# A change to a kernel

A Trainium2 kernel in raw Bass for eight cores. Each change is traced through the code before it is run; then its result is given, and at the end why.

## The inputs

From the reference program:

~~~python
D_MODEL = 1024
BATCH = 2
SEQ = 8192
DEPTH = 2
N_MEM = 256
D_A = D_MODEL // 2
D_B = D_MODEL // 2
A_KERNEL = 31
B_KERNEL = 3
D_EVEN_IN = 2 * D_A + 3 * D_B
CHUNK = 128
C_GROUPS = 8
D_C = D_MODEL
C_GROUP_DIM = D_C // C_GROUPS
XA_HEADS = 4
XA_HEAD_DIM = D_MODEL // XA_HEADS
D_FF = ((8 * D_MODEL // 3 + 255) // 256) * 256
N_EVEN = (DEPTH + 1) // 2
N_ODD = DEPTH // 2
RMS_EPS = 1e-6
LN_EPS = 1e-5
kernel_name = 'hybrid_conv_sgu_memxattn_encoder'
def setup_inputs(seed: int = 0) -> dict:
    key = jax.random.key(seed)
    ks = iter(jax.random.split(key, 40))
    def nrm(shape, scale):
        return jax.random.normal(next(ks), shape, jnp.float32) * scale
    def gain(shape):
        return 1.0 + 0.1 * jax.random.normal(next(ks), shape, jnp.float32)
    D = D_MODEL
    return {
        'x': nrm((BATCH, SEQ, D), 1.0),
        'mem': nrm((BATCH, N_MEM, D), 1.0),
        'g_mix': gain((DEPTH, D)),
        'g_xattn': gain((DEPTH, D)),
        'g_mem': gain((DEPTH, D)),
        'g_ffn': gain((DEPTH, D)),
        'g_final': gain((D,)),
        'ev_w_in': nrm((N_EVEN, D, D_EVEN_IN), D ** -0.5),
        'ev_a_conv_w': nrm((N_EVEN, A_KERNEL, D_A), A_KERNEL ** -0.5),
        'ev_a_conv_b': nrm((N_EVEN, D_A), 0.02),
        'ev_a_ln_g': gain((N_EVEN, D_A)),
        'ev_a_ln_b': nrm((N_EVEN, D_A), 0.02),
        'ev_b_conv_w': nrm((N_EVEN, B_KERNEL, D_B), B_KERNEL ** -0.5),
        'ev_b_conv_b': nrm((N_EVEN, D_B), 0.02),
        'ev_w_out': nrm((N_EVEN, D_A + D_B, D), (D_A + D_B) ** -0.5),
        'od_w_in': nrm((N_ODD, D, 2 * D_C), D ** -0.5),
        'od_c_ln_g': gain((N_ODD, D_C)),
        'od_c_ln_b': nrm((N_ODD, D_C), 0.02),
        'od_w_s': nrm((N_ODD, C_GROUPS, CHUNK, CHUNK), CHUNK ** -0.5),
        'od_b_s': gain((N_ODD, C_GROUPS, CHUNK)),
        'od_w_out': nrm((N_ODD, D_C, D), D_C ** -0.5),
        'xa_w_q': nrm((DEPTH, D, D), D ** -0.5),
        'xa_w_k': nrm((DEPTH, D, D), D ** -0.5),
        'xa_w_v': nrm((DEPTH, D, D), D ** -0.5),
        'xa_w_o': nrm((DEPTH, D, D), D ** -0.5),
        'ffn_w_gate': nrm((DEPTH, D, D_FF), D ** -0.5),
        'ffn_w_up': nrm((DEPTH, D, D_FF), D ** -0.5),
        'ffn_w_down': nrm((DEPTH, D_FF, D), D_FF ** -0.5),
    }
~~~

## The kernel

This version passes the check below. Parts that the changes do not touch are left out, as marked.

~~~python
import numpy as np
import concourse.bass as bass
import concourse.mybir as mybir
from concourse.bass_utils import run_bass_kernel_spmd
F32 = mybir.dt.float32
BF16 = mybir.dt.bfloat16
AF = mybir.ActivationFunctionType
ALU = mybir.AluOpType
NCORES = 8
D = 1024
KC = 8
SEQ = 8192
TCORE = 2048
TH = 1024
NHALF = 2
TT = 512
NTT = TH // TT
HALO = 16
XROWS = TH + 2 * HALO
DFF = 2816
FC = DFF // 128
NMEM = 256
NS = 4
WSLOT = 4096
RMS_EPS = 1e-6
# ... lines 26 to 28 left out
V_GMIX, V_GXA, V_GMEM, V_GFFN, V_GFIN = 0, 16, 32, 48, 64
V_CAW, V_CAB, V_LAG, V_LAB, V_CBW, V_CBB, V_LCG, V_LCB, NV = 72, 196, 200, 204, 208, 220, 224, 232, 240
# ... lines 31 to 38 left out
class Ring:
    def __init__(self, items):
        self.items = items
        self.i = 0
    def next(self):
        it = self.items[self.i % len(self.items)]
        self.i += 1
        return it
class Prog:
# ... lines 48 to 51 left out
        self.final_dma = set()
    def add(self, eng, fn, reads=(), writes=(), dma=None):
        o = Op()
        o.eng, o.fn, o.dma, o.need_inc, o.idx, o.dma_val = eng, fn, dma, False, None, None
# ... lines 56 to 93 left out
    def emit(self, nc, block, esem, dsem):
        def make(name):
            ops = self.streams[name]
            def body(e):
                waited = {}
                for o in ops:
                    need = {}
                    for d in o.deps:
                        if d.dma is not None:
                            key, val, h = ("d", d.dma), d.dma_val, dsem[d.dma]
                        else:
                            key, val, h = ("e", d.eng, d.idx[0]), d.idx[1], esem[(d.eng, d.idx[0])]
                        if need.get(key, (0, None))[0] < val:
                            need[key] = (val, h)
                    for key, (val, h) in need.items():
                        if key[0] == "e":
                            later = [k for k in waited if k[0] == "e" and k[1] == key[1] and k[2] > key[2]]
                            if later:
                                continue
                        if waited.get(key, 0) < val:
                            e.wait_ge(h, val)
                            waited[key] = val
                    ins = o.fn(e)
                    if o.dma is not None:
                        ins.then_inc(dsem[o.dma], 16)
                    elif o.need_inc:
                        ins.then_inc(esem[(name, o.idx[0])], 1)
# ... lines 121 to 129 left out
class Buf:
    __slots__ = ("t", "slot", "dma")
    def __init__(self, t, slot, dma=None):
        self.t = t
        self.slot = slot
        self.dma = dma
class Builder:
    def __init__(self):
        self.nc = bass.Bass("TRN2", target_bir_lowering=False)
        self.P = Prog()
        self.off = SB_BASE
# ... lines 141 to 147 left out
        self.xb = {}
        self._declare_dram()
        self._alloc()
    def sb(self, name, shape, dtype):
        sz = 4 if dtype == F32 else 2
        n = 1
        for s in shape[1:]:
            n *= s
        off = (self.off + 31) // 32 * 32
        t = self.nc.alloc_sbuf_tensor_at(name, list(shape), dtype, offset=off)
        self.off = off + n * sz
        assert self.off <= SB_LIMIT, (name, self.off)
        return t
    def _declare_dram(self):
# ... lines 162 to 172 stand in the diff
        self.od_w_out = din("od_w_out", [D, D])
        self.xa_w = {n: din("xa_w_" + n, [2, D, D]) for n in "qkvo"}
# ... lines 175 to 186 stand in the diff
        self.hTh_s = [S(f"hTh{k}") for k in range(KC)]
        self.nTh = self.sb("nTh", [128, KC, 2 * HALO], BF16)
        self.nTh_s = [S(f"nTh{k}") for k in range(KC)]
        self.ident = self.sb("ident", [128, 128], F32)
        self.ident_s = S("ident")
        self.ones = self.sb("ones", [128, 128], BF16)
        self.ones_s = S("ones")
        self.vec = self.sb("vec", [128, NV], F32)
        self.vec_s = S("vec")
        self.diagA = self.sb("diagA", [128, 4, 31, 128], BF16)
        self.diagA_s = S("diagA")
        self.diagB = self.sb("diagB", [128, 4, 3, 128], BF16)
        self.diagB_s = S("diagB")
        self.w_sT = self.sb("w_sT", [128, 8, 128], BF16)
# ... lines 201 to 213 stand in the diff
        self.small_s = S("small")
        self.epsc = self.sb("epsc", [128, 2], F32)
        self.epsc_s = S("epsc")
        u0 = self.off
        self.y = self.sb("y", [128, KC, TH], BF16)
# ... lines 219 to 229 stand in the diff
        self.a_ext_s = [S(f"a_ext{j}") for j in range(4)]
        self.ac = self.sb("ac", [128, 4, TT], F32)
        self.ac_s = [S(f"ac{j}") for j in range(4)]
        self.acb = self.sb("acb", [128, 4, TT], BF16)
# ... lines 234 to 248 stand in the diff
        self.oT = self.sb("oT", [128, KC, TH], BF16)
        self.oT_s = [[S(f"oT{k}_{t}") for t in range(NTT)] for k in range(KC)]
        self.pT = Ring([Buf(self.sb(f"pT{i}", [128, 2, TT], BF16), S(f"pT{i}")) for i in range(2)])
        self.kT = self.sb("kT", [128, KC, NMEM], BF16)
        self.kT_s = [S(f"kT{m}") for m in range(KC)]
        self.vv = self.sb("vv", [128, 2, D], BF16)
        self.vv_s = [S(f"vv{m}") for m in range(2)]
        u_end = max(u_end, self.off)
# ... lines 257 to 267 stand in the diff
        self.ps = [nc.alloc_psum_tensor(f"ps{i}", [128, TT], F32) for i in range(8)]
        self.ps_s = [S(f"ps{i}") for i in range(8)]
    def bank(self):
        for _ in range(16):
            b = self.bank_i % 8
            self.bank_i += 1
            if b in self.reserved:
                continue
            sl = self.ps_s[b]
            if sl.w is not None and not sl.r:
                continue
            return b
        raise RuntimeError("no free PSUM bank")
    def push(self, key, fn, lag=2):
        self.dq.append((fn, key, self.tickc + lag))
    def tick(self, n=None):
        self.tickc += 1
        n = self.tick_n if n is None else n
        while n > 0 and self.dq and self.dq[0][2] <= self.tickc:
            self.dq.pop(0)[0]()
            n -= 1
    def want(self, key):
        while any(e[1] == key for e in self.dq):
            self.dq.pop(0)[0]()
# ... lines 292 to 300 left out
    def norm_job(self, key, src_k, src_s, n, gcol, dst_k, dst_s):
        P = self.P
        st = {"b": None, "cnt": 0, "r": None}
        def sq(k):
            if st["b"] is None:
                st["b"] = self.bank()
                self.reserved.add(st["b"])
            b = st["b"]
            ps = self.ps[b]
            first, last = st["cnt"] == 0, st["cnt"] == KC - 1
            st["cnt"] += 1
            q = self.sqr.next()
            P.add("act", lambda e: e.activation(out=q.t[:, 0:n], in_=src_k(k), func=AF.Square),
                  reads=[src_s[k]], writes=[q.slot])
            P.add("pe", lambda e: e.matmul(ps[:, 0:n], lhsT=self.ones[:, :], rhs=q.t[:, 0:n], start=first, stop=last),
                  reads=[q.slot, self.ones_s], writes=[self.ps_s[b]])
        def rstd():
            assert st["cnt"] == KC
            st["r"] = self.rstd_bc(st["b"], n, 1.0 / D, RMS_EPS)
            self.reserved.discard(st["b"])
        def scale(k):
            r = st["r"]
            P.add("dve", lambda e: e.scalar_tensor_tensor(out=dst_k(k), in0=src_k(k),
                                                          scalar=self.vec[:, gcol + k:gcol + k + 1],
                                                          in1=r.t[:, 0:n], op0=ALU.mult, op1=ALU.mult),
                  reads=[src_s[k], r.slot, self.vec_s], writes=[dst_s[k]])
# ... lines 327 to 345 stand in the diff
        ps = self.ps[b]
        np_ = len(pairs)
        def fn(e):
            ins = None
            for i, (l, r) in enumerate(pairs):
                ins = e.matmul(ps[:, 0:n], lhsT=l, rhs=r, start=(i == 0), stop=(i == np_ - 1))
            return ins
        o = self.P.add("pe", fn, reads=reads, writes=[self.ps_s[b]])
        self.tick()
        return o
    def ld(self, w2d, c0, cw, kc, after=()):
# ... lines 357 to 360 left out
        src = w2d[:, c0:c0 + cw].rearrange("(k p) c -> p k c", p=128)
        self.P.add("pool", lambda e: e.dma_start(out=view, in_=src), reads=list(after), writes=[self.wbuf_s[i]],
                   dma=f"w{i}")
        return view, self.wbuf_s[i]
    def rstd_bc(self, b, n, scale, eps, extra_sub=None):
        ps = self.ps[b]
# ... lines 367 to 385 left out
    def rsqrt_small(self, src, dst, tmp, scale, eps):
        ec = 0 if eps == RMS_EPS else 1
        self.P.add("act", lambda e: e.activation(out=tmp, in_=src, func=AF.Ln, scale=scale,
                                                 bias=self.epsc[:, ec:ec + 1]),
                   reads=[self.small_s, self.epsc_s], writes=[self.small_s])
        self.P.add("act", lambda e: e.activation(out=dst, in_=tmp, func=AF.Exp, scale=-0.5),
                   reads=[self.small_s], writes=[self.small_s])
    def linear(self, slab, slab_s, mloc, kc, rhs_k, rhs_s, n):
        b = self.bank()
        pairs = [(slab[:, k, mloc * 128:(mloc + 1) * 128], rhs_k(k)) for k in range(kc)]
# ... lines 396 to 409 stand in the diff
                m = s_ * (cw // 128) + ml
# ... lines 411 to 420 stand in the diff
            sl1 = self.ld(w2d, 512, 512, kc)
            block(sl0[0], sl0[1], 0, 512, 0)
            block(sl1[0], sl1[1], 1, 512, 0)
            block(sl0[0], sl0[1], 0, 512, 1)
            block(sl1[0], sl1[1], 1, 512, 1)
        else:
            for s_ in range(D // 128):
# ... lines 428 to 436 stand in the diff
        P.add("sp", lambda e: e.dma_start(out=self.vec[:, :], in_=self.vecs), writes=[self.vec_s], dma="vec")
        P.add("pool", lambda e: e.memset(self.ident[:, :], 0.0), writes=[self.ident_s])
        P.add("pool", lambda e: e.affine_select(out=self.ident[:, :], in_=self.ident[:, :], pattern=[[-1, 128]],
                                                compare_op=ALU.not_equal, fill=1.0, base=0, channel_multiplier=1),
              reads=[self.ident_s], writes=[self.ident_s])
        P.add("pool", lambda e: e.memset(self.ones[:, :], 1.0), writes=[self.ones_s])
        P.add("pool", lambda e: e.memset(self.epsc[:, 0:1], RMS_EPS), writes=[self.epsc_s])
# ... lines 444 to 474 stand in the diff
                                       start=True, stop=True),
              reads=[self.w_sT_s, self.ones_s], writes=[self.ps_s[b2]])
        for gl in range(4):
            g = half * 4 + gl
            P.add("dve", lambda e, g=g, gl=gl: e.scalar_tensor_tensor(
                out=self.sgb[:, g, :], in0=ps2[:, gl * 128:(gl + 1) * 128],
                scalar=self.vec[:, V_LCB + g:V_LCB + g + 1], in1=self.sgb[:, g, :], op0=ALU.mult, op1=ALU.add),
                reads=[self.ps_s[b2], self.vec_s, self.sgb_s], writes=[self.sgb_s])
    def setup_diag(self, js, with_b, after=()):
        P = self.P
        for j in js:
            for k0 in range(0, 31, 4):
                nk = min(4, 31 - k0)
                c0 = V_CAW + j * 31 + k0
                P.add("pool", lambda e, j=j, k0=k0, nk=nk, c0=c0: e.tensor_tensor(
# ... lines 490 to 492 left out
                    op=ALU.mult), reads=[self.ident_s, self.vec_s] + list(after), writes=[self.diagA_s])
        if with_b:
            for j in range(4):
                P.add("pool", lambda e, j=j: e.tensor_tensor(
                    out=self.diagB[:, j, :, :],
# ... lines 498 to 660 stand in the diff
        tiles = [(tt, TT) for tt in range(NTT)] + [(-1, 2 * HALO)]
        def rhs_of(tt):
            if tt >= 0:
                self.want(("n", tt))
                sl = slice(tt * TT, (tt + 1) * TT)
# ... lines 666 to 681 left out
        for tt, n in tiles:
# ... lines 683 to 703 left out
        for tt in range(NTT):
# ... lines 705 to 707 left out
            for j in range(4):
                b = self.bank()
                pairs = [(self.diagA[:, j, k, :], self.a_ext[:, j, tt * TT + k + 1:tt * TT + k + 1 + TT])
# ... lines 711 to 733 left out
            msq = self.t32.next()
            P.add("dve", lambda e, mean=mean, msq=msq: e.tensor_tensor(out=msq.t[:, :], in0=mean.t[:, :],
                                                                      in1=mean.t[:, :], op=ALU.mult),
                  reads=[mean.slot], writes=[msq.slot])
# ... lines 738 to 744 stand in the diff
                      reads=[self.ac_s[j], mean.slot], writes=[self.ac_s[j]])
                P.add("dve", lambda e, j=j, rstd=rstd: e.tensor_tensor(out=self.ac[:, j, :], in0=self.ac[:, j, :],
                                                                      in1=rstd.t[:, :], op=ALU.mult),
                      reads=[self.ac_s[j], rstd.slot], writes=[self.ac_s[j]])
                P.add("act", lambda e, j=j, sl=sl: e.activation(
                    out=self.y[:, j, sl], in_=self.ac[:, j, :], func=AF.Silu,
                    scale=self.vec[:, V_LAG + j:V_LAG + j + 1], bias=self.vec[:, V_LAB + j:V_LAB + j + 1]),
# ... lines 752 to 755 left out
        for tt, n in tiles:
            for j in range(4):
# ... lines 758 to 764 left out
                if tt >= 0:
                    c0 = 1 + tt * TT
# ... lines 767 to 775 left out
        for tt in range(NTT):
# ... lines 777 to 791 left out
        self.proj_residual(self.ev_w_out, self.y, self.y_s, KC, nxt=V_GXA)
    def l1_mixer(self):
        P = self.P
# ... lines 795 to 798 left out
        sm = self.small
        mv = sm[:, 0:8].rearrange("p (c two) -> p c two", two=2)
        for tt in range(NTT):
            self.want(("n", tt))
            for cc in range(4):
                c = tt * 4 + cc
                for fh in range(2):
                    b = self.bank()
                    slab, ss = sv[fh]
                    pairs = [(self.nT[:, k, c * 128:(c + 1) * 128], slab[:, k, :]) for k in range(KC)]
# ... lines 809 to 812 left out
                st = self.t32.next()
# ... lines 814 to 823 left out
            P.add("act", lambda e: e.activation(out=sm[:, 12:16], in_=sm[:, 8:12], func=AF.Exp, scale=-0.5),
                  reads=[self.small_s], writes=[self.small_s])
            for cc in range(4):
                c = tt * 4 + cc
                P.add("dve", lambda e, cc=cc, c=c: e.tensor_scalar(
# ... lines 829 to 834 stand in the diff
                slab, ss = su[g // 4]
                bs = self.bank()
                ps = self.ps[bs]
                def fn(e, ps=ps, tt=tt, g=g):
                    ins = None
                    for cc in range(4):
                        c = tt * 4 + cc
                        ins = e.matmul(ps[:, cc * 128:(cc + 1) * 128], lhsT=self.v_ln[:, c, g * 128:(g + 1) * 128],
                                       rhs=self.w_sT[:, g, :], start=True, stop=True)
                    return ins
# ... lines 845 to 862 left out
        self.proj_residual(self.od_w_out, self.y, self.y_s, KC, nxt=V_GXA + 8)
    def xattn(self, l):
        P = self.P
        sm = self.small
        wk, wv = self.xa_w["k"][l], self.xa_w["v"][l]
        for s in range(2):
# ... lines 869 to 875 stand in the diff
        for s in range(2):
            slab, ss = self.ld(wv, s * 512, 512, KC)
# ... lines 878 to 884 stand in the diff
        wq = self.xa_w["q"][l]
        for s in range(2):
            slab, ss = self.ld(wq, s * 512, 512, KC)
            for tt in range(NTT):
                self.want(("n", tt))
                sl = slice(tt * TT, (tt + 1) * TT)
# ... lines 891 to 900 left out
        def stage_a(i):
            hh, tt = its[i]
            sl = slice(tt * TT, (tt + 1) * TT)
            pT = pTs[i] = self.pT.next()
            for mc in range(2):
                b = self.bank()
                pairs = [(self.kT[:, 2 * hh + hc, mc * 128:(mc + 1) * 128], self.qT[:, 2 * hh + hc, sl])
# ... lines 908 to 913 left out
        def stage_b(i):
# ... lines 915 to 926 left out
            for oc in range(2):
                b = self.bank()
                f0 = (2 * hh + oc) * 128
                pairs = [(self.vv[:, mc, f0:f0 + 128], pT.t[:, mc, :]) for mc in range(2)]
# ... lines 931 to 940 left out
    def ffn(self, l):
        P = self.P
        wg, wu, wd = self.ffn_w_gate[l], self.ffn_w_up[l], self.ffn_w_down[l]
        for s in range(6):
# ... lines 945 to 947 left out
            for tt in range(NTT):
                self.want(("n", tt))
                sl = slice(tt * TT, (tt + 1) * TT)
                for fl in range(cw // 128):
# ... lines 952 to 956 left out
                    t = self.t32.next()
                    P.add("act", lambda e, t=t, bg=bg: e.activation(out=t.t[:, :], in_=self.ps[bg][:, :], func=AF.Silu),
                          reads=[self.ps_s[bg]], writes=[t.slot])
                    P.add("dve", lambda e, t=t, bu=bu, f=f, sl=sl: e.tensor_tensor(
# ... lines 961 to 968 stand in the diff
        for s in old_slots:
            if s.w is not None:
                ws.append(s.w)
            for k, r in s.r.items():
                rs[(k, id(r))] = r
        for n in new_slots:
            for i, w in enumerate(ws):
                n.r[("fw", i)] = w
            for k, r in rs.items():
                n.r[("fr",) + k] = r
    def flat(self, *groups):
        out = []
        for g in groups:
            if isinstance(g, Slot):
                out.append(g)
            else:
                for x in g:
                    out.extend(self.flat(x))
# ... lines 987 to 1020 stand in the diff
                elif name.startswith("xa"):
# ... lines 1022 to 1037 stand in the diff
        from contextlib import ExitStack
        with ExitStack() as st:
            neps = self.P.assign()
            esem = {(e, i): st.enter_context(nc.semaphore(f"s_{e}{i}")) for e in Prog.ENGS for i in range(neps[e])}
            dsem = {n: st.enter_context(nc.semaphore("d_" + n)) for n in dma_names}
# ... lines 1043 to 1053 left out
def _host_inputs(inp):
    f = lambda a: np.ascontiguousarray(np.asarray(a, np.float32))
    x = f(inp["x"])
    mem = f(inp["mem"])
    vec = np.zeros((128, NV), np.float32)
# ... lines 1059 to 1070 left out
    vec[:, V_LAG:V_LAG + 4] = _fm(inp["ev_a_ln_g"][0])
    vec[:, V_LAB:V_LAB + 4] = _fm(inp["ev_a_ln_b"][0])
    vec[:, V_CBB:V_CBB + 4] = _fm(inp["ev_b_conv_b"][0])
    vec[:, V_LCG:V_LCG + 8] = _fm(inp["od_c_ln_g"][0])
# ... lines 1075 to 1081 stand in the diff
        "ffn_w_gate": f(inp["ffn_w_gate"]), "ffn_w_up": f(inp["ffn_w_up"]), "ffn_w_down": f(inp["ffn_w_down"]),
    }
# ... lines 1084 to 1100 stand in the diff
    nc = _get_program()
    in_maps = _host_inputs(inputs)
    res = run_bass_kernel_spmd(nc, in_maps, core_ids=list(range(NCORES)))
# ... lines 1104 to 1108 stand in the diff
~~~

## The check

Each version is built for the chip and then run in the instruction-level simulator with its race detector on. The run must end, and the outputs must be finite and agree with the reference within bounds. A version can fail by a data race, a semaphore race, a deadlock, NaN or inf, wrong values, a read of memory that it has not written, or a refusal by the build. The simulator fills memory that was never written with NaN and refuses most reads of bytes that still belong to an earlier tile. The race detector takes semaphore waits and drains, with what follows from them, as order. Queue order serves between TensorE's matmuls and transposes, except in the row-tile case below; on another engine it does not order a compute instruction's write after an earlier compute instruction's read, whatever the distance. It also counts as data races, when nothing orders them, two engines on one PSUM bank and 32-partition quadrant, reads included; two matmuls from different row tiles of one tiling mode into one bank and quadrant; and two Pool instructions in which different Q7 cores both read or both write the same 16 partitions, the cores being counted from each operand's start partition. A wait on an engine's compute instruction covers its earlier compute instructions. Most reads of SBUF or PSUM bytes last written under another tensor's name are refused, padding included.

## Change 1, to the kernel above

~~~diff
--- before.py
+++ after.py
@@ -162,11 +162,11 @@
         nc = self.nc
         def din(name, shape):
             return nc.dram_tensor(name, list(shape), F32, kind="ExternalInput").ap()
-        self.x_in = din("x_in", [NHALF, XROWS, D])
-        self.mem = din("mem", [NMEM, D])
+        self.x_in = din("x_in", [NHALF, D, XROWS])
+        self.mem = din("mem", [D, NMEM])
         self.vecs = din("vecs", [128, NV])
         self.lnc = din("lnc", [3, D])
-        self.od_w_s = din("od_w_s", [8, 128, 128])
+        self.od_w_s = din("od_w_s", [128, 8, 128])
         self.ev_w_in = din("ev_w_in", [D, 2560])
         self.ev_w_out = din("ev_w_out", [D, D])
         self.od_w_in = din("od_w_in", [D, 2048])
@@ -175,12 +175,12 @@
         self.ffn_w_gate = din("ffn_w_gate", [2, D, DFF])
         self.ffn_w_up = din("ffn_w_up", [2, D, DFF])
         self.ffn_w_down = din("ffn_w_down", [2, DFF, D])
-        self.out = nc.dram_tensor("out", [TCORE, D], F32, kind="ExternalOutput").ap()
+        self.out = nc.dram_tensor("out", [D, TCORE], F32, kind="ExternalOutput").ap()
     def _alloc(self):
         nc = self.nc
         S = Slot
-        self.hT = self.sb("hT", [128, KC, TH], F32)
-        self.hT_s = [[S(f"hT{k}_{t}") for t in range(NTT)] for k in range(KC)]
+        self.hb = [self.sb(f"hT{i}", [128, KC, TT], F32) for i in range(3)]
+        self.hb_s = [[S(f"hT{i}_{k}") for k in range(KC)] for i in range(3)]
         self.nT = self.sb("nT", [128, KC, TH], BF16)
         self.nT_s = [[S(f"nT{k}_{t}") for t in range(NTT)] for k in range(KC)]
         self.hTh = self.sb("hTh", [128, KC, 2 * HALO], F32)
@@ -201,13 +201,11 @@
         self.w_sT_s = S("w_sT")
         self.wbuf = [self.sb(f"wbuf{i}", [128, WSLOT], BF16) for i in range(NS)]
         self.wbuf_s = [S(f"wbuf{i}") for i in range(NS)]
-        self.xs = Ring([Buf(self.sb(f"xs{i}", [128, D], F32), S(f"xs{i}"), f"xs{i}") for i in range(3)])
         self.sqr = Ring([Buf(self.sb(f"sq{i}", [128, TT], BF16), S(f"sq{i}")) for i in range(4)])
         self.rsr = Ring([Buf(self.sb(f"rs{i}", [128, TT], F32), S(f"rs{i}")) for i in range(2)])
         self.t32 = Ring([Buf(self.sb(f"t32_{i}", [128, TT], F32), S(f"t32_{i}")) for i in range(4)])
         self.memnT = self.sb("memnT", [128, 2, KC, NMEM], BF16)
-        self.memnT_s = S("memnT")
-        self.junk_s = S("junk")
+        self.memnT_s = [S("memnT0"), S("memnT1")]
         self.sgb = self.sb("sgb", [128, 8, 128], F32)
         self.sgb_s = S("sgb")
         self.small = self.sb("small", [128, 16], F32)
@@ -219,11 +217,8 @@
         self.y_s = [[S(f"y{k}_{t}") for t in range(NTT)] for k in range(KC)]
         u1 = self.off
         self.off = u0
-        self.mst = self.sb("mst", [128, 2, D], F32)
-        self.mst_s = [S(f"mst{i}") for i in range(2)]
-        self.wst = self.sb("wst", [128, 2, 512], F32)
-        self.wst_s = [S(f"wst{i}") for i in range(2)]
-        self.junk = self.sb("junk", [128, D], BF16)
+        self.mst = self.sb("mst", [128, KC, NMEM], F32)
+        self.mst_s = S("mst")
         assert self.off <= u1
         self.off = u1
         self.a_ext = self.sb("a_ext", [128, 4, XROWS], BF16)
@@ -234,15 +229,14 @@
         self.acb_s = [S(f"acb{j}") for j in range(4)]
         self.sqa = self.sb("sqa", [128, 4, TT], BF16)
         self.sqa_s = [S(f"sqa{j}") for j in range(4)]
-        self.xh = self.sb("xh", [2 * HALO, D], F32)
-        self.xh_s = S("xh")
         u_end = self.off
         self.off = u1
         self.v_ln = self.sb("v_ln", [128, 8, D], BF16)
         self.v_ln_s = [S(f"v_ln{c}") for c in range(8)]
+        u_end = max(u_end, self.off)
+        self.off = u0
         self.vg4 = self.sb("vg4", [128, 4, D], F32)
         self.vg4_s = [S(f"vg4_{c}") for c in range(4)]
-        u_end = max(u_end, self.off)
         self.off = u0
         self.qT = self.sb("qT", [128, KC, TH], BF16)
         self.qT_s = [[S(f"qT{k}_{t}") for t in range(NTT)] for k in range(KC)]
@@ -257,11 +251,6 @@
         self.off = u0
         self.hid = self.sb("hid", [128, FC, TH], BF16)
         self.hid_s = [[S(f"hid{f}_{t}") for t in range(NTT)] for f in range(FC)]
-        u_end = max(u_end, self.off)
-        self.off = u0
-        self.nf = [self.sb(f"nf{t}", [128, KC, TT], F32) for t in range(NTT)]
-        self.nf_s = [[S(f"nf{t}_{k}") for k in range(KC)] for t in range(NTT)]
-        self.os = Ring([Buf(self.sb(f"os{i}", [128, D], F32), S(f"os{i}"), f"os{i}") for i in range(4)])
         u_end = max(u_end, self.off)
         self.off = u_end
         self.union_slot = S("union")
@@ -327,19 +316,40 @@
         class J:
             pass
         j = J()
-        j.key, j.sq, j.rstd, j.scale = key, sq, rstd, scale
+        j.key, j.sq, j.rstd, j.scale, j.st = key, sq, rstd, scale, st
+        def scale_with(other, k):
+            st["r"] = other.st["r"]
+            scale(k)
+        j.scale_with = scale_with
         return j
     def push_finish(self, j, lag):
         self.push(j.key, j.rstd, lag)
         for k in range(0, KC, 2):
             self.push(j.key, lambda k=k: (j.scale(k), j.scale(k + 1)), lag)
-    def main_job(self, tt, gcol, final=False):
+    def main_job(self, h, tt, gcol):
+        hb, hs = self.htile(h, tt)
         sl = slice(tt * TT, (tt + 1) * TT)
-        if final:
-            return self.norm_job(("n", tt), lambda k: self.hT[:, k, sl], [self.hT_s[k][tt] for k in range(KC)], TT,
-                                 gcol, lambda k: self.nf[tt][:, k, :], self.nf_s[tt])
-        return self.norm_job(("n", tt), lambda k: self.hT[:, k, sl], [self.hT_s[k][tt] for k in range(KC)], TT,
+        return self.norm_job(("n", tt), lambda k: hb[:, k, :], hs, TT,
                              gcol, lambda k: self.nT[:, k, sl], [self.nT_s[k][tt] for k in range(KC)])
+    def final_job(self, h, tt):
+        hb, hs = self.htile(h, tt)
+        return self.norm_job(("f", tt), lambda k: hb[:, k, :], hs, TT, V_GFIN, lambda k: hb[:, k, :], hs)
+    def htile(self, h, tt):
+        i = (2 * h + tt) % 3
+        return self.hb[i], self.hb_s[i]
+    def push_final(self, j, h, tt):
+        self.push(j.key, j.rstd, 1)
+        hb, hs = self.htile(h, tt)
+        c0 = h * TH + tt * TT
+        def piece(k):
+            j.scale(k)
+            j.scale(k + 1)
+            self.P.add("sp", lambda e: e.dma_start(
+                out=self.out[k * 128:(k + 2) * 128, c0:c0 + TT].rearrange("(k p) c -> p k c", p=128),
+                in_=hb[:, k:k + 2, :]), reads=[hs[k], hs[k + 1]], dma=f"os{k // 2}")
+            self.P.final_dma.add(f"os{k // 2}")
+        for k in range(0, KC, 2):
+            self.push(j.key, lambda k=k: piece(k), 1)
     def union_switch(self, new_slots):
         pass
     def mm_group(self, b, pairs, n, reads):
@@ -396,14 +406,14 @@
         self.mm_group(b, pairs, n, reads=[slab_s] + list(rhs_s))
         return b
     def residual_add(self, b, m, tt):
-        sl = slice(tt * TT, (tt + 1) * TT)
+        hb, hs = self.htile(self.h, tt)
         ps = self.ps[b]
-        self.P.add("dve", lambda e: e.tensor_tensor(out=self.hT[:, m, sl], in0=self.hT[:, m, sl], in1=ps[:, :],
-                                                    op=ALU.add),
-                   reads=[self.ps_s[b], self.hT_s[m][tt]], writes=[self.hT_s[m][tt]])
+        self.P.add("dve", lambda e: e.tensor_tensor(out=hb[:, m, :], in0=hb[:, m, :], in1=ps[:, :], op=ALU.add),
+                   reads=[self.ps_s[b], hs[m]], writes=[hs[m]])
     def proj_residual(self, w2d, src, src_s, kc, nxt=None, final=False):
         lag = 2 if kc == KC else 1
-        jobs = [self.main_job(tt, nxt, final) for tt in range(NTT)] if nxt is not None else None
+        h = self.h
+        jobs = [self.final_job(h, tt) if final else self.main_job(h, tt, nxt) for tt in range(NTT)]
         def block(slab, ss, s_, cw, tt):
             sl = slice(tt * TT, (tt + 1) * TT)
             for ml in range(cw // 128):
@@ -411,10 +421,12 @@
                 b = self.linear(slab, ss, ml, kc, lambda k, sl=sl: src[:, k, sl],
                                 [src_s[k][tt] for k in range(kc)], TT)
                 self.residual_add(b, m, tt)
-                if jobs is not None:
-                    j = jobs[tt]
-                    self.push(j.key, lambda j=j, m=m: j.sq(m), lag)
-                    if m == KC - 1 and not final:
+                j = jobs[tt]
+                self.push(j.key, lambda j=j, m=m: j.sq(m), lag)
+                if m == KC - 1:
+                    if final:
+                        self.push_final(j, h, tt)
+                    else:
                         self.push_finish(j, lag)
         if kc == KC:
             sl0 = self.ld(w2d, 0, 512, kc)
@@ -428,9 +440,8 @@
                 slab, ss = self.ld(w2d, s_ * 128, 128, kc)
                 for tt in range(NTT):
                     block(slab, ss, s_, 128, tt)
-                    if jobs is not None and not final and s_ == KC - 1 and tt == 0:
+                    if not final and s_ == KC - 1 and tt == 0:
                         self.want(jobs[0].key)
-        return jobs
     def setup(self):
         P = self.P
         nc = self.nc
@@ -444,31 +455,16 @@
         P.add("pool", lambda e: e.memset(self.epsc[:, 1:2], LN_EPS), reads=[self.epsc_s], writes=[self.epsc_s])
     def setup_dma(self):
         P = self.P
-        for mc in range(2):
-            P.add("sp", lambda e, mc=mc: e.dma_start(out=self.mst[:, mc, :], in_=self.mem[mc * 128:(mc + 1) * 128, :]),
-                  writes=[self.mst_s[mc]], dma=f"mst{mc}")
-        for half in range(2):
-            P.add("sp", lambda e, half=half: e.dma_start(
-                out=self.wst[:, half, :].rearrange("p (g q) -> p g q", q=128),
-                in_=self.od_w_s[half * 4:(half + 1) * 4].rearrange("g p q -> p g q")),
-                writes=[self.wst_s[half]], dma=f"wst{half}")
+        P.add("sp", lambda e: e.dma_start(out=self.mst[:, :, :], in_=self.mem.rearrange("(k p) m -> p k m", p=128)),
+              writes=[self.mst_s], dma="mst")
         P.add("sp", lambda e: e.dma_start(out=self.sgb[:, :, :].rearrange("p g q -> p (g q)"),
                                           in_=self.lnc[2, :].partition_broadcast(128)),
               writes=[self.sgb_s], dma="sgb")
     def setup_ws(self, half):
         P = self.P
-        b = self.bank()
-        ps = self.ps[b]
-        def fn(e):
-            ins = None
-            for i in range(4):
-                ins = e.transpose(ps[:, i * 128:(i + 1) * 128], self.wst[:, half, i * 128:(i + 1) * 128],
-                                  self.ident[:, :])
-            return ins
-        P.add("pe", fn, reads=[self.wst_s[half], self.ident_s], writes=[self.ps_s[b]])
-        P.add("act", lambda e: e.activation(
-            out=self.w_sT[:, half * 4:(half + 1) * 4, :], in_=ps[:, :].rearrange("p (g q) -> p g q", q=128),
-            func=AF.Copy), reads=[self.ps_s[b]], writes=[self.w_sT_s])
+        if half == 0:
+            P.add("pool", lambda e: e.dma_start(out=self.w_sT[:, :, :], in_=self.od_w_s), writes=[self.w_sT_s],
+                  dma="w_s")
         b2 = self.bank()
         ps2 = self.ps[b2]
         P.add("pe", lambda e: e.matmul(ps2[:, :], lhsT=self.ones[:, :], rhs=self.w_sT[:, half * 4:(half + 1) * 4, :],
@@ -498,163 +494,38 @@
                     in0=self.ident[:, :].unsqueeze(1).to_broadcast([128, 3, 128]),
                     in1=self.vec[:, V_CBW + j * 3:V_CBW + (j + 1) * 3].unsqueeze(2).to_broadcast([128, 3, 128]),
                     op=ALU.mult), reads=[self.ident_s, self.vec_s], writes=[self.diagB_s])
-    def setup_mem(self, mc):
-        P = self.P
-        sm = self.small
-        x = self.mst[:, mc, :]
-        xs_ = self.mst_s[mc]
-        c0 = 4 + mc * 4
-        P.add("act", lambda e: e.activation(out=self.junk[:, :], in_=x, func=AF.Square, accum_out=sm[:, c0:c0 + 1]),
-              reads=[xs_], writes=[self.junk_s, self.small_s])
-        self.rsqrt_small(sm[:, c0:c0 + 1], sm[:, c0 + 2:c0 + 3], sm[:, c0 + 1:c0 + 2], 1.0 / D, RMS_EPS)
-        P.add("dve", lambda e: e.tensor_scalar(out=x, in0=x, scalar1=sm[:, c0 + 2:c0 + 3], scalar2=None, op0=ALU.mult),
-              reads=[xs_, self.small_s], writes=[xs_])
-        for hf in range(2):
-            b = self.bank()
-            ps = self.ps[b]
-            def fn(e, ps=ps, hf=hf):
-                ins = None
-                for i in range(4):
-                    dc = hf * 4 + i
-                    ins = e.transpose(ps[:, i * 128:(i + 1) * 128], self.mst[:, mc, dc * 128:(dc + 1) * 128],
-                                      self.ident[:, :])
-                return ins
-            P.add("pe", fn, reads=[xs_, self.ident_s], writes=[self.ps_s[b]])
-            for l in range(2):
-                gc = V_GMEM + l * 8 + hf * 4
-                P.add("dve", lambda e, ps=ps, l=l, hf=hf, gc=gc: e.tensor_tensor(
-                    out=self.memnT[:, l, hf * 4:(hf + 1) * 4, mc * 128:(mc + 1) * 128],
-                    in0=ps[:, :].rearrange("p (a b) -> p a b", b=128),
-                    in1=self.vec[:, gc:gc + 4].unsqueeze(2).to_broadcast([128, 4, 128]), op=ALU.mult),
-                    reads=[self.ps_s[b], self.vec_s], writes=[self.memnT_s])
-    def x_dma(self, h, tb):
-        x = self.xs.next()
-        self.xb[(h, tb)] = x
-        self.P.add("sp", lambda e: e.dma_start(out=x.t[:, :], in_=self.x_in[h, tb * 128:(tb + 1) * 128, :]),
-                   writes=[x.slot], dma=x.dma)
-    def load_prefetch(self, h):
-        for tb in range(3):
-            self.x_dma(h, tb)
-    def load_x(self, h, st=None, fence=None, norm1=None):
-        P = self.P
-        def tile(tb):
-            x = self.xb.pop((h, tb))
-            tt = tb // 4
-            for hf in range(2):
-                b = self.bank()
-                ps = self.ps[b]
-                def fn(e, ps=ps, hf=hf):
-                    ins = None
-                    for i in range(4):
-                        dc = hf * 4 + i
-                        ins = e.transpose(ps[:, i * 128:(i + 1) * 128], x.t[:, dc * 128:(dc + 1) * 128],
-                                          self.ident[:, :])
-                    return ins
-                P.add("pe", fn, reads=[x.slot, self.ident_s], writes=[self.ps_s[b]])
-                dst = self.hT[:, hf * 4:(hf + 1) * 4, tb * 128:(tb + 1) * 128]
-                src = ps[:, :].rearrange("p (a b) -> p a b", b=128)
-                wr = [self.hT_s[hf * 4 + i][tt] for i in range(4)]
-                if (tb + hf) % 2 == 0 and not (st is not None and tb >= 4):
-                    P.add("act", lambda e, dst=dst, src=src: e.activation(out=dst, in_=src, func=AF.Copy),
-                          reads=[self.ps_s[b]], writes=wr)
-                else:
-                    P.add("dve", lambda e, dst=dst, src=src: e.tensor_copy(out=dst, in_=src),
-                          reads=[self.ps_s[b]], writes=wr)
-            if tb + 3 < TH // 128:
-                self.x_dma(h, tb + 3)
-        def halo_dma():
-            P.add("sp", lambda e: e.dma_start(out=self.xh[:, :], in_=self.x_in[h, TH:XROWS, :]),
-                  writes=[self.xh_s], dma="xh")
-        def halo():
-            b = self.bank()
-            ps = self.ps[b]
-            def fn(e):
-                ins = None
-                for dc in range(KC):
-                    ins = e.transpose(ps[:, dc * 32:(dc + 1) * 32], self.xh[:, dc * 128:(dc + 1) * 128],
-                                      self.ident[0:32, 0:32])
-                return ins
-            P.add("pe", fn, reads=[self.xh_s, self.ident_s], writes=[self.ps_s[b]])
-            P.add("dve", lambda e: e.tensor_copy(out=self.hTh[:, :, :],
-                                                 in_=ps[:, 0:256].rearrange("p (a b) -> p a b", b=32)),
-                  reads=[self.ps_s[b]], writes=self.hTh_s)
-        if st is None:
-            self.load_prefetch(h)
-            halo_dma()
-        for tb in range(4):
-            tile(tb)
-            self.tick()
-        j0 = self.main_job(0, V_GMIX)
-        j1 = self.main_job(1, V_GMIX)
+    def setup_mem(self):
+        ms = [self.mst_s] * KC
+        jobs = [self.norm_job("setup", lambda k: self.mst[:, k, :], ms, NMEM, V_GMEM + l * 8,
+                              lambda k, l=l: self.memnT[:, l, k, :], [self.memnT_s[l]] * KC) for l in range(2)]
+        j0, j1 = jobs
+        for k in range(KC):
+            self.push("setup", lambda k=k: j0.sq(k), 6)
+        self.push("setup", j0.rstd, 6)
+        for k in range(KC):
+            self.push("setup", lambda k=k: (j0.scale(k), j1.scale_with(j0, k)), 6)
+    def x_dma(self, h, tt):
+        hb, hs = self.htile(h, tt)
+        for k in range(0, KC, 2):
+            self.P.add("sp", lambda e, k=k: e.dma_start(
+                out=hb[:, k:k + 2, :],
+                in_=self.x_in[h, k * 128:(k + 2) * 128, tt * TT:(tt + 1) * TT].rearrange("(k p) c -> p k c", p=128)),
+                writes=[hs[k], hs[k + 1]], dma=f"x{k // 2}_{tt}")
+    def halo_dma(self, h):
+        self.P.add("sp", lambda e: e.dma_start(
+            out=self.hTh[:, :, :], in_=self.x_in[h, :, TH:XROWS].rearrange("(k p) c -> p k c", p=128)),
+            writes=self.hTh_s, dma="xh")
+    def load_x(self, h, tt):
+        j = self.main_job(h, tt, V_GMIX)
+        for k in range(KC):
+            self.push(j.key, lambda k=k: j.sq(k), 1)
+        self.push_finish(j, 1)
+    def load_halo(self):
         jh = self.norm_job("halo", lambda k: self.hTh[:, k, :], self.hTh_s, 2 * HALO, V_GMIX,
                            lambda k: self.nTh[:, k, :], self.nTh_s)
-        k0, k1 = j0.key, j1.key
-        if st is not None:
-            for k in range(KC):
-                self.push(k0, lambda k=k: j0.sq(k), 0)
-            self.push(k0, norm1, 0)
-            self.push(k0, j0.rstd, 0)
-            self.push(k0, lambda: (j0.scale(0), j0.scale(1), j0.scale(2), j0.scale(3)), 0)
-            self.push(k0, lambda: (j0.scale(4), j0.scale(5), j0.scale(6), j0.scale(7)), 0)
-            for f in st:
-                self.push(k0, f, 0)
-            self.push(k0, fence, 0)
-            self.push(k0, halo_dma, 0)
-            for tb in range(4, 8):
-                self.push(k1, lambda tb=tb: tile(tb), 0)
-        else:
-            for k in range(4):
-                self.push(k0, lambda k=k: j0.sq(k), 0)
-            self.push(k1, lambda: tile(4), 0)
-            for k in range(4, 8):
-                self.push(k0, lambda k=k: j0.sq(k), 0)
-            self.push(k1, lambda: tile(5), 0)
-            self.push(k0, j0.rstd, 0)
-            self.push(k0, lambda: (j0.scale(0), j0.scale(1), j0.scale(2), j0.scale(3)), 0)
-            self.push(k1, lambda: tile(6), 0)
-            self.push(k0, lambda: (j0.scale(4), j0.scale(5), j0.scale(6), j0.scale(7)), 0)
-            self.push(k1, lambda: tile(7), 0)
-        for k in range(KC):
-            self.push(k1, lambda k=k: j1.sq(k), 1)
-        self.push_finish(j1, 1)
-        self.push("halo", halo, 0)
         for k in range(KC):
             self.push("halo", lambda k=k: jh.sq(k), 1)
         self.push_finish(jh, 1)
-    def store_norm(self, j, drain=True):
-        if drain:
-            self.want(j.key)
-        j.rstd()
-        for k in range(KC):
-            j.scale(k)
-    def store_pieces(self, h, act_tiles=()):
-        P = self.P
-        def piece(tt, tb):
-            x = self.os.next()
-            for hf in range(2):
-                b = self.bank()
-                ps = self.ps[b]
-                def fn(e, ps=ps, hf=hf):
-                    ins = None
-                    for i in range(4):
-                        dc = hf * 4 + i
-                        ins = e.transpose(ps[:, i * 128:(i + 1) * 128], self.nf[tt][:, dc, tb * 128:(tb + 1) * 128],
-                                          self.ident[:, :])
-                    return ins
-                rd = [self.nf_s[tt][hf * 4 + i] for i in range(4)]
-                P.add("pe", fn, reads=rd + [self.ident_s], writes=[self.ps_s[b]])
-                dst = x.t[:, hf * 512:(hf + 1) * 512]
-                if hf == 0 or tt in act_tiles:
-                    P.add("act", lambda e, dst=dst, ps=ps: e.activation(out=dst, in_=ps[:, :], func=AF.Copy),
-                          reads=[self.ps_s[b]], writes=[x.slot])
-                else:
-                    P.add("dve", lambda e, dst=dst, ps=ps: e.tensor_copy(out=dst, in_=ps[:, :]),
-                          reads=[self.ps_s[b]], writes=[x.slot])
-            r0 = h * TH + tt * TT + tb * 128
-            P.add("sp", lambda e: e.dma_start(out=self.out[r0:r0 + 128, :], in_=x.t[:, :]),
-                  reads=[x.slot], dma=x.dma)
-        P.final_dma.update(b.dma for b in self.os.items)
-        return [lambda tt=tt, tb=tb: piece(tt, tb) for tt in range(NTT) for tb in range(4)]
     def l0_mixer(self):
         P = self.P
         W = self.ev_w_in
@@ -738,7 +609,7 @@
             rstd = self.rstd_bc(b2, TT, 1.0 / 512, LN_EPS, extra_sub=msq)
             if tt == 0:
                 self.want("setup")
-                self.phase_fence(self.mst_s + self.wst_s + [self.junk_s], self.flat(self.y_s))
+                self.phase_fence([self.mst_s], self.flat(self.y_s))
             for j in range(4):
                 P.add("dve", lambda e, j=j, mean=mean: e.tensor_tensor(out=self.ac[:, j, :], in0=self.ac[:, j, :],
                                                                       in1=mean.t[:, :], op=ALU.subtract),
@@ -829,6 +700,7 @@
                     out=self.v_ln[:, c, :], in0=self.vg4[:, cc, :], scalar1=sm[:, 2 * cc:2 * cc + 1],
                     scalar2=sm[:, 12 + cc:13 + cc], op0=ALU.subtract, op1=ALU.mult),
                     reads=[self.vg4_s[cc], self.small_s], writes=[self.v_ln_s[c]])
+        self.phase_fence(self.vg4_s, self.flat(self.y_s))
         for tt in range(NTT):
             sl = slice(tt * TT, (tt + 1) * TT)
             for g in range(8):
@@ -869,7 +741,7 @@
             slab, ss = self.ld(wk, s * 512, 512, KC)
             for ml in range(4):
                 m = s * 4 + ml
-                b = self.linear(slab, ss, ml, KC, lambda k: self.memnT[:, l, k, :], [self.memnT_s], NMEM)
+                b = self.linear(slab, ss, ml, KC, lambda k: self.memnT[:, l, k, :], [self.memnT_s[l]], NMEM)
                 P.add("act", lambda e, b=b, m=m: e.activation(out=self.kT[:, m, :], in_=self.ps[b][:, 0:NMEM],
                                                               func=AF.Copy),
                       reads=[self.ps_s[b]], writes=[self.kT_s[m]])
@@ -878,7 +750,7 @@
             for mc in range(2):
                 b = self.bank()
                 pairs = [(self.memnT[:, l, k, mc * 128:(mc + 1) * 128], slab[:, k, :]) for k in range(KC)]
-                self.mm_group(b, pairs, TT, reads=[ss, self.memnT_s])
+                self.mm_group(b, pairs, TT, reads=[ss, self.memnT_s[l]])
                 P.add("act", lambda e, b=b, mc=mc, s=s: e.activation(out=self.vv[:, mc, s * 512:(s + 1) * 512],
                                                                      in_=self.ps[b][:, :], func=AF.Copy),
                       reads=[self.ps_s[b]], writes=[self.vv_s[mc]])
@@ -961,8 +833,12 @@
                         out=self.hid[:, f, sl], in0=self.ps[bu][:, :], in1=t.t[:, :], op=ALU.mult),
                         reads=[self.ps_s[bu], t.slot], writes=[self.hid_s[f][tt]])
         if l == 0:
-            return self.proj_residual(wd, self.hid, self.hid_s, FC, nxt=V_GMIX + 8)
-        return self.proj_residual(wd, self.hid, self.hid_s, FC, nxt=V_GFIN, final=True)
+            self.proj_residual(wd, self.hid, self.hid_s, FC, nxt=V_GMIX + 8)
+            return
+        if self.h + 1 < NHALF:
+            self.load_x(self.h + 1, 0)
+            self.load_halo()
+        self.proj_residual(wd, self.hid, self.hid_s, FC, final=True)
     def phase_fence(self, old_slots, new_slots):
         ws = []
         rs = {}
@@ -987,34 +863,35 @@
         return out
     def build(self):
         nc = self.nc
-        S_l0 = self.flat(self.a_ext_s, self.y_s, self.ac_s, self.acb_s, self.sqa_s, self.xh_s)
+        S_l0 = self.flat(self.a_ext_s, self.y_s, self.ac_s, self.acb_s, self.sqa_s)
         S_l1 = self.flat(self.v_ln_s, self.vg4_s, self.y_s)
         S_xa = self.flat(self.qT_s, self.oT_s, [b.slot for b in self.pT.items], self.kT_s, self.vv_s)
         S_ff = self.flat(self.hid_s)
-        S_fn = self.flat(self.nf_s, [b.slot for b in self.os.items])
+        phases = [("l0", S_l0), ("xa0", S_xa), ("ff0", S_ff), ("l1", S_l1), ("xa1", S_xa), ("ff1", S_ff)]
         self.setup()
-        prev = None
-        st = None
+        self.x_dma(0, 0)
+        self.halo_dma(0)
+        self.x_dma(0, 1)
+        self.setup_dma()
+        self.x_dma(1, 0)
+        self.h = 0
+        self.load_x(0, 0)
+        self.load_x(0, 1)
+        self.load_halo()
+        self.setup_mem()
+        for i in range(2):
+            self.push("setup", lambda i=i: self.setup_ws(i), 6)
+        prev = S_l0
         for h in range(NHALF):
-            phases = [("l0", S_l0), ("xa0", S_xa), ("ff0", S_ff), ("l1", S_l1), ("xa1", S_xa), ("ff1", S_ff)]
-            if st is None:
-                self.load_x(h)
-            else:
-                self.load_x(h, st, lambda: self.phase_fence(S_fn, S_l0),
-                            lambda j=jobs[1]: self.store_norm(j, drain=False))
-            if h == 0:
-                self.setup_dma()
-                for i in range(2):
-                    self.push("setup", lambda i=i: self.setup_mem(i), 6)
-                for i in range(2):
-                    self.push("setup", lambda i=i: self.setup_ws(i), 6)
-            prev = S_l0
-            jobs = None
+            self.h = h
             for name, slots in phases:
                 if slots is not prev:
                     self.phase_fence(prev, slots)
                 prev = slots
                 if name == "l0":
+                    if h > 0:
+                        self.push(("n", 1), lambda h=h: self.x_dma(h, 1), 1)
+                        self.load_x(h, 1)
                     self.l0_mixer()
                 elif name == "l1":
                     self.l1_mixer()
@@ -1022,16 +899,8 @@
                     self.xattn(int(name[2]))
                 else:
                     if name == "ff1" and h + 1 < NHALF:
-                        self.load_prefetch(h + 1)
-                    jobs = self.ffn(int(name[2]))
-            self.phase_fence(prev, S_fn)
-            prev = S_fn
-            self.store_norm(jobs[0])
-            if h + 1 == NHALF:
-                self.store_norm(jobs[1])
-            st = self.store_pieces(h, act_tiles=(0, 1) if h + 1 < NHALF else (0,))
-        for f in st:
-            f()
+                        self.halo_dma(h + 1)
+                    self.ffn(int(name[2]))
         self.flush()
         assert not self.reserved, self.reserved
         dma_names = sorted(self.P.dma_cnt.keys())
@@ -1075,7 +944,7 @@
     vec[:, V_LCB:V_LCB + 8] = _fm(inp["od_c_ln_b"][0])
     lnc = np.stack([f(inp["od_c_ln_g"])[0], f(inp["od_c_ln_b"])[0], f(inp["od_b_s"])[0].reshape(-1)], 0)
     shared = {
-        "vecs": vec, "lnc": np.ascontiguousarray(lnc), "od_w_s": f(inp["od_w_s"])[0],
+        "vecs": vec, "lnc": np.ascontiguousarray(lnc), "od_w_s": np.ascontiguousarray(f(inp["od_w_s"])[0].transpose(2, 0, 1)),
         "ev_w_in": f(inp["ev_w_in"])[0], "ev_w_out": f(inp["ev_w_out"])[0],
         "od_w_in": f(inp["od_w_in"])[0], "od_w_out": f(inp["od_w_out"])[0],
         "xa_w_q": f(inp["xa_w_q"]), "xa_w_k": f(inp["xa_w_k"]), "xa_w_v": f(inp["xa_w_v"]), "xa_w_o": f(inp["xa_w_o"]),
@@ -1084,17 +953,17 @@
     in_maps = []
     for c in range(NCORES):
         b, s0 = c // 4, (c % 4) * TCORE
-        xin = np.zeros((NHALF, XROWS, D), np.float32)
+        xin = np.zeros((NHALF, D, XROWS), np.float32)
         for h in range(NHALF):
             t0 = s0 + h * TH
-            xin[h, :TH] = x[b, t0:t0 + TH]
+            xin[h, :, :TH] = x[b, t0:t0 + TH].T
             lo = max(t0 - HALO, 0)
-            xin[h, TH + HALO - (t0 - lo):TH + HALO] = x[b, lo:t0]
+            xin[h, :, TH + HALO - (t0 - lo):TH + HALO] = x[b, lo:t0].T
             hi = min(t0 + TH + HALO, SEQ)
-            xin[h, TH + HALO:TH + HALO + (hi - t0 - TH)] = x[b, t0 + TH:hi]
+            xin[h, :, TH + HALO:TH + HALO + (hi - t0 - TH)] = x[b, t0 + TH:hi].T
         m = dict(shared)
         m["x_in"] = xin
-        m["mem"] = mem[b]
+        m["mem"] = np.ascontiguousarray(mem[b].T)
         in_maps.append(m)
     return in_maps
 def kernel(**inputs):
@@ -1104,5 +973,5 @@
     out = np.empty((2, SEQ, D), np.float32)
     for c in range(NCORES):
         b, s0 = c // 4, (c % 4) * TCORE
-        out[b, s0:s0 + TCORE] = np.asarray(res.results[c]["out"])
+        out[b, s0:s0 + TCORE] = np.asarray(res.results[c]["out"]).T
     return out
~~~

### Trace

1. The hunks, in order.
- DRAM: `x_in` becomes [2, D, 1056], `mem` [D, 256], `od_w_s` [128, 8, 128], `out` [D, 2048].
- `_alloc`: `hT` becomes three tiles `hb[0..2]` of [128, 8, 512] fp32. `xs`, `wst`, `junk`, `xh`, `nf` and `os` go. `mst` becomes [128, 8, 256] at u0, `memnT_s` splits in two, and `vg4` moves from after `v_ln` to u0, over `y`.
- Norm jobs: `scale_with`, `final_job`, `htile` (index `(2 * h + tt) % 3`), and `push_final` with stores on `os0..os3`.
- `residual_add` and `proj_residual` use `htile(self.h, tt)`; final stores are queued inside.
- Setup: one `mst` DMA, one casting `w_s` DMA on the Pool queue, `setup_mem` as norm jobs.
- Load: `x_dma` with semaphores `x{k // 2}_{tt}`, `halo_dma`, `load_x`, `load_halo`.
- Fences: `mst` to `y`, and `vg4` to `y` in `l1_mixer`.
- `ffn`, `build`, host: prefetch of the next half, new schedule, transposed host arrays.

2. Space. `hb` is 3 * 16384 = 49152 bytes against 32768 before, +16384. `xs` gives back 3 * 4096 = 12288. The old union's largest regions were `nf` plus `os`, 32768 + 16384 = 49152, and l1 at 49152. Now l0 is 16384 + 8448 + 8192 + 4096 + 4096 = 41216, l1 is 32768, xattn is 16384 + 16384 + 4096 + 4096 + 4096 = 45056, and `hid` is 22 * 2048 = 45056. The union shrinks by 4096. Net 16384 - 12288 - 4096 = 0 bytes, so the limit met before is met again.

3. Layouts. The old path transposed `wst[p, g, q]` to `w_sT[q, g, p]`; the host's `transpose(2, 0, 1)` gives [q, g, p]. The DMA casts fp32 to bf16 and is issued with `P.add("pool", ...)`; the Trainium skill's page on DMA allows a cast only from GpSimd, so this is legal. `setup_ws(0)` writes all eight groups before the ones matmuls read them, with `w_sT_s` named on both sides. The host slices of `xin` put 1024 columns, then the left and right halos, in the order the old rows had. The output is transposed back by `.T`. Values agree.

4. `setup_mem`. Does j1 lack a sum? It takes `other.st["r"]` from j0 through `scale_with`, and both read the same `mst`, so the shared rstd is right. `j1.sq` is never run, so no bank is reserved for it. Could the two-item `rsr` ring be reused before the last scale? The queue is popped from the front, so no other queued rstd comes between; at tt == 0 the layer norm takes one `rstd_bc` and then `self.want("setup")` drains the rest. One call cannot wrap two items. `mst` is 8192 bytes inside `y`, and `self.phase_fence([self.mst_s], self.flat(self.y_s))` follows that drain, before the printed `y` write.

5. `vg4` over `y`. Both take 16384 bytes. `y` is first written in the second loop of `l1_mixer`; all `vg4` reads for tt = 0 and 1 are emitted in the first loop. `self.phase_fence(self.vg4_s, self.flat(self.y_s))` stands between the loops and carries writers and readers over. Entry from `ff0` is fenced by `S_l1`, which holds `vg4_s` and `y_s`. No unordered overlap remains there.

6. Tile rotation. (h, tt): (0,0) gives 0, (0,1) gives 1, (1,0) gives 2, (1,1) gives 3 % 3 = 0. Tile 0 is refilled by `x_dma(1, 1)`, queued by `self.push(("n", 1), ...)` when l0 of half 1 begins. The final stores of half 0 were queued earlier in the same list, so they are traced first, and the refill's `writes=[hs[k], hs[k + 1]]` meets their reads of the same slots. The data order is asked for; whether the semaphore delivers it depends on step 8.

7. Initial loads, run by hand on the SP stream: `vec`; `x_dma(0, 0)` on x0_0, x1_0, x2_0, x3_0 into `hb[0]`; `xh`; `x_dma(0, 1)` on x0_1..x3_1 into `hb[1]`; `mst`; `sgb`; then `x_dma(1, 0)`. In the last call tt is 0, so the names are again x0_0..x3_0, with `hb[2]` as destination. Does anything hold the second x0_0 DMA until the first has landed? Its only slots are `hb_s[2][0]` and `hb_s[2][1]`, which nobody has touched. The earlier SP DMAs also name fresh slots, so `emit` finds no slot dependency and no wait appears in between. Both DMAs add to `dsem["x0_0"]` with `ins.then_inc(dsem[o.dma], 16)`: the first is counted to 16, the second to 32.
The consumer is ACT's Square of `hb[0][:, 0, :]`, whose wait is x0_0 >= 16. The Trainium skill's DMA page says that up to 16 engines each post a +1, that completion is not FIFO per issuing engine, and that two DMAs in flight sharing a semaphore let a wait pass before the first has fully landed. Value 16 can therefore be made of some increments of the (0,0) load and some of the (1,0) load. The same holds for x1_0, x2_0 and x3_0.

8. Could the builder close it? Lines 56 to 93 of `Prog` are left out, so an implicit edge between DMAs of one name cannot be read. In the old code every shown name was bound to one buffer (`xs{i}`, `os{i}`, `w{i}`), so slot order already serialised each name and no such edge was needed.
The stores repeat the pattern: (0,0) and (0,1) both use os0..os3 from different tiles. SP issues (0,1)'s stores before `x_dma(1, 1)`. That refill waits os0 >= 16 for the (0,0) store, and the (0,1) store, counted to 32, can supply part of the 16. This is a second instance of the fault, on a write after read.

9. Remaining names. `xh` is used twice, but the second DMA writes `hTh_s`, whose readers waited for the first, so that name has one DMA in flight. `mst` and `w_s` are used once. The final wait on os0..os3 is for the whole total, which no mixture can reach early.

10. Weighing. Shapes, space, fences and values hold. The shared x0_0..x3_0 semaphores carry two unordered loads from the very start, before any compute, on every schedule the printed lines allow. The os semaphores come later. The forecast is a semaphore race at the first wait on an x*_0 semaphore; the doubt is the unseen part of `Prog`.

Verdict before the run: it fails with a semaphore race (chance of passing: 17 in 100).

### Result

The version failed with a semaphore race.

~~~text
SemaphoreRace: SP (I-15666) increments semaphore 120:d_x0_0 from 16 to 32 and is not ordered after Activation (I-10287)'s wait for it >= 16, which can be met by SP (I-15655) (incremented it to 16) and also by this update: on hardware the wait may pass after either.
~~~

## Trying a fix

Step 7 found it: `SP (I-15655)` is the (0,0) load, `SP (I-15666)` the (1,0) load raising `d_x0_0` from 16 to 32, and `Activation (I-10287)` the Square's wait. Naming semaphores by `htile` index separates them; step 8's `os` names need the same.

~~~diff
--- before.py
+++ after.py
@@ -347,6 +347,6 @@
             self.P.add("sp", lambda e: e.dma_start(
                 out=self.out[k * 128:(k + 2) * 128, c0:c0 + TT].rearrange("(k p) c -> p k c", p=128),
-                in_=hb[:, k:k + 2, :]), reads=[hs[k], hs[k + 1]], dma=f"os{k // 2}")
-            self.P.final_dma.add(f"os{k // 2}")
+                in_=hb[:, k:k + 2, :]), reads=[hs[k], hs[k + 1]], dma=f"os{k // 2}_{(2 * h + tt) % 3}")
+            self.P.final_dma.add(f"os{k // 2}_{(2 * h + tt) % 3}")
         for k in range(0, KC, 2):
             self.push(j.key, lambda k=k: piece(k), 1)
@@ -511,5 +511,5 @@
                 out=hb[:, k:k + 2, :],
                 in_=self.x_in[h, k * 128:(k + 2) * 128, tt * TT:(tt + 1) * TT].rearrange("(k p) c -> p k c", p=128)),
-                writes=[hs[k], hs[k + 1]], dma=f"x{k // 2}_{tt}")
+                writes=[hs[k], hs[k + 1]], dma=f"x{k // 2}_{(2 * h + tt) % 3}")
     def halo_dma(self, h):
         self.P.add("sp", lambda e: e.dma_start(
~~~

Only tile 0 uses its load and store names twice. Its refill follows the first store, hence the old load waits; its second store follows the refill's wait on the first. Load names grow from 8 to 12 and store names from 4 to 12. From number 120 that stays well below 256. The left-out slot rules, and a fault hidden behind the first in the new schedule, remain the risks. Chance of passing: 84 in 100.

The patched version passed the check.

The run confirms that both sets of names together pass; it does not show the `os` half alone to be needed, and the patched version was not run on a chip. The patch cures the fault: the early load of half 1 keeps its place and no order is added. It gives up 12 more semaphores, 4 for loads and 8 for stores. That the refill waits for the stores and old readers of `hb[0]` rests on left-out lines of `Prog`, though the pass agrees with it.

## Why change 1 failed

The message reports an increment that can help to meet a wait and is not ordered after that wait. Such an increment has to be ordered after the wait, or after the increments which the wait counted. Before the change each `xs{i}` name belonged to one buffer, so the buffer's slot supplied that order. With names that follow the tile index, it does so again.

A chip would be exposed: the Trainium skill's DMA page says that up to 16 engines each add 1, that completion is not FIFO per issuing engine, and that two DMAs in flight on one semaphore were seen to pass a wait with stale data. How often it would strike here was not measured.

The trace in hindsight. Step 7 decided it, and its finding holds. Step 2's sums recount to a net of 0 bytes, and step 6's tile indices 0, 1, 2, 0 hold; the repair builds its names on them. Step 8 rested partly on the left-out lines of `Prog`; the message settles that no edge there orders the second load's update after the wait. Step 8's second fault, the `os` names, was not reported in the failing run. The patched version no longer has it, since the store names carry the tile index too.

To carry over. When a change moves a DMA earlier or gives its data more buffers, check each semaphore name that several DMAs share: an increment that a wait does not count must be ordered after that wait or after the increments which it counts. A name tied to one buffer gets that order from the buffer's slot; a name shared by several buffers can let a wait for 16 be met by another transfer's increments.
